# A change to a kernel

A Trainium2 kernel in raw Bass. Each change is traced through the code before it is run; then its result is given, and at the end why.

## The inputs

From the reference program:

~~~python
D_MODEL = 1024
BATCH = 1
SEQ = 256
DEPTH = 1
HEAD_DIM = 64
DIL_GROUPS = ((128, 1), (512, 4), (2048, 16))
N_DIL_GROUPS = 3
DIL_HEADS = 4
MOBA_HEADS = 8
MOBA_BLOCK = 256
MOBA_TOPK = 3
MOBA_Q_CHUNK = 16
N_SELF_HEADS = N_DIL_GROUPS * DIL_HEADS + MOBA_HEADS
REL_BUCKETS = 32
REL_MAX_DIST = 2048
N_MEM = 256
CROSS_HEADS = 4
CROSS_HEAD_DIM = 128
PEER_HEADS = 8
PEER_N_KEYS = 128
PEER_N_EXPERTS = PEER_N_KEYS * PEER_N_KEYS
PEER_KEY_DIM = 256
PEER_TOPK = 16
PEER_TOKEN_CHUNK = 128
RMS_EPS = 1e-6
NEG_INF = -1e30
DIL_WIDTH = N_DIL_GROUPS * 3 * DIL_HEADS * HEAD_DIM
MOBA_WIDTH = 3 * MOBA_HEADS * HEAD_DIM
GATE_WIDTH = 2 * D_MODEL
IN_COLS = DIL_WIDTH + MOBA_WIDTH + GATE_WIDTH
kernel_name = 'hybrid_dilated_moba_peer_layer'
_drawn_inputs = setup_inputs
def setup_inputs(seed: int = 0) -> dict:
    key = jax.random.key(seed)
    ks = jax.random.split(key, 20)
    f32 = jnp.float32
    D = D_MODEL
    def nrm(k, shape, scale):
        return jax.random.normal(k, shape, f32) * scale
    def gain(k, shape):
        return 1.0 + 0.05 * jax.random.normal(k, shape, f32)
    wa = DIL_HEADS * HEAD_DIM
    wb = MOBA_HEADS * HEAD_DIM
    wc = CROSS_HEADS * CROSS_HEAD_DIM
    return {
        'x': nrm(ks[0], (BATCH, SEQ, D), 1.0),
        'mem': nrm(ks[1], (BATCH, N_MEM, D), 1.0),
        'rel_bias': nrm(ks[2], (REL_BUCKETS, N_SELF_HEADS), 0.5),
        'g_mix': gain(ks[3], (DEPTH, D)),
        'w_in': nrm(ks[4], (DEPTH, D, IN_COLS), D ** -0.5),
        'b_gate': nrm(ks[5], (DEPTH, GATE_WIDTH), 0.02),
        'w_branch_a': nrm(ks[6], (DEPTH, wa, D), wa ** -0.5),
        'w_branch_b': nrm(ks[7], (DEPTH, wb, D), wb ** -0.5),
        'w_out': nrm(ks[8], (DEPTH, D, D), D ** -0.5),
        'g_cross': gain(ks[9], (DEPTH, D)),
        'g_mem': gain(ks[10], (DEPTH, D)),
        'w_q_cross': nrm(ks[11], (DEPTH, D, wc), D ** -0.5),
        'w_kv_cross': nrm(ks[12], (DEPTH, D, 2 * wc), D ** -0.5),
        'w_o_cross': nrm(ks[13], (DEPTH, wc, D), wc ** -0.5),
        'g_ffn': gain(ks[14], (DEPTH, D)),
        'w_q_peer': nrm(ks[15], (DEPTH, D, PEER_HEADS * PEER_KEY_DIM), D ** -0.5),
        'peer_sub_keys': nrm(ks[16], (DEPTH, 2, PEER_N_KEYS, PEER_KEY_DIM // 2), (PEER_KEY_DIM // 2) ** -0.5),
        'peer_u': nrm(ks[17], (DEPTH, PEER_N_EXPERTS, D), D ** -0.5),
        'peer_v': nrm(ks[18], (DEPTH, PEER_N_EXPERTS, D), 0.5),
        'g_final': gain(ks[19], (D,)),
    }
def setup_inputs(seed=0):
    import zlib
    import numpy as np
    out = dict(_drawn_inputs(seed))
    spreads = {}
    factors = {'b_gate': 5.849, 'g_cross': 2.932}
    for name, (base, spread) in spreads.items():
        noise = np.random.default_rng([zlib.crc32(name.encode()), seed]).standard_normal(out[name].shape)
        drawn = base * np.exp(spread * noise) if base else spread * noise
        out[name] = jnp.asarray(drawn.astype(out[name].dtype))
    for name, factor in factors.items():
        out[name] = (out[name] * factor).astype(out[name].dtype)
    return out
~~~

## The kernel

This version passes the check below. Parts that the changes do not touch are left out, as marked.

~~~python
from contextlib import ExitStack
import numpy as np
import concourse.bass as bass
from concourse import mybir
ALU = mybir.AluOpType
ACT = mybir.ActivationFunctionType
AX = mybir.AxisListType
F32 = mybir.dt.float32
F32R = mybir.dt.float32r
U32 = mybir.dt.uint32
BF16 = mybir.dt.bfloat16
F16 = mybir.dt.float16
P = 128
D = 1024
S = 256
TILES = S // P
CHUNKS = D // P
HEAD_DIM = 64
DIL_HEADS, DIL_GROUPS = 4, 3
# ... lines 20 to 22 left out
CROSS_HEADS, CROSS_DIM = 4, 128
PEER_HEADS, PEER_KEYS, TOPK = 8, 128, 16
EPS = 1e-6
MASKED = -1e30
LINE = 383
LINE_PAD = 384
LINE_COPIES = 16
LINE_AFTER = "qkv4"
BIAS_BEHIND = [f"qkv{5 + a}" for a in range(P // LINE_COPIES)]
MEM_AFTER = "qkv3"
MEM_NORM_AT = 4
PAIR_ROWS = [(0, 1, 16), (1, 1, 8), (2, 1, 5), (3, 1, 4), (4, 1, 3), (5, 3, 2), (8, 8, 1)]
PAIRS = sum(n * w for _, n, w in PAIR_ROWS)
BEST_ROWS = [(0, 1, 0, 8), (1, 1, 0, 4), (2, 2, 0, 2), (4, 4, 0, 1)]
OTHER_ROWS = [(0, 1, 8, 8), (1, 1, 4, 4), (2, 1, 2, 3), (3, 1, 2, 2), (4, 1, 1, 2), (5, 3, 1, 1), (8, 8, 0, 1)]
BEST_PAIRS = sum(n * w for _, n, _, w in BEST_ROWS)
PANEL = 2048
GATE_ORDER = [0, 1, 2, 5, 6, 7, 3, 4]
PANELS = ([f"qkv{j}" for j in range(15)] + [f"gate{j}" for j in GATE_ORDER]
          + ["branch_a", "branch_b0", "branch_b1", "kv0", "kv1"] + [f"out{j}" for j in range(4)] + ["kv2", "kv3"]
          + [f"qcross{j}" for j in range(2)] + [f"ocross{j}" for j in range(2)]
          + [f"qpeer{j}" for j in range(PEER_HEADS)])
RAW_RING = 2
SPLIT_RING = 3
RING = 8
GROUP = 2
DIAGS = 4
UNITS = TILES * PEER_HEADS
SLOTS = UNITS * TOPK
GROUPS = SLOTS // GROUP
BUFFERS = 17
SINGLES_FROM = 10
HALVED = 2
OWN_PLACE_OVER = 2
QUERIES_FIRST = 3
BLOCKS = 24
GATHERED_KEYS = PEER_KEYS - BLOCKS
GATHERED = GATHERED_KEYS * PEER_KEYS
EXPERTS = PEER_KEYS * PEER_KEYS
FIRST_SHARE, SECOND_SHARE = 1.0 / PEER_KEYS, (PEER_KEYS + 1.0) / EXPERTS
CHUNK = 16
LISTED = 2 * CHUNK
TOKEN_CHUNKS = S // CHUNK
PIECES = 2
TO_WHOLE = 1.5 * 2 ** 23
GATE_SCALE = 2.0 ** 14
ROUTE_STEPS = 15
WAITING_STEPS = (2, 3, 4, 7, 8, 9, 10, 13, 14)
RANK_STEPS_EARLY, RANK_STEPS_LATE = 9, 8
PICK_STEPS_EARLY, PICK_STEPS_LATE = 5, 4
def over_slots(unit, first, last):
    n = last - first + 1
    return {first + i: [(unit, k + 1) for k in range(ROUTE_STEPS * i // n, ROUTE_STEPS * (i + 1) // n)]
            for i in range(n)}
LATE_ROUTES = {8: 20, 3: 29, 4: 42, 9: 50, 5: 57, 10: 64, 6: 71, 7: 78, 11: 85, 12: 91, 13: 97, 14: 103, 15: 109}
EARLY_ROUTES = {1: (0, 8), 2: (9, 18)}
EARLY_ROUTED = len(EARLY_ROUTES)
ROUTED_AS = {unit: n for n, unit in enumerate([0] + list(EARLY_ROUTES) + list(LATE_ROUTES))}
LATE_STEPS = {1: 0, 2: 0, 3: 1, 4: 1, 6: 4, 7: 4, 8: 5, 9: 5, 10: 5, 12: 8, 13: 8, 14: 9}
ROUTE_AT = {}
for unit, between in EARLY_ROUTES.items():
    ROUTE_AT.update(over_slots(unit, *between))
GATES_AT = {10: 1, 19: 2}
SOFTMAX_BEHIND = {3: 1, 8: 2}
RANKS_BEHIND, TOP_BEHIND, ROWS_BEHIND = {}, {}, {}
for unit, begun in LATE_ROUTES.items():
    for step, at in LATE_STEPS.items():
        ROUTE_AT.setdefault(begun + at, []).append((unit, step))
    RANKS_BEHIND[(begun + 1) // GROUP] = unit
    TOP_BEHIND[(begun + 5) // GROUP] = unit
    ROWS_BEHIND[(begun + 9) // GROUP] = unit
    GATES_AT[begun + 10] = unit
# ... lines 95 to 105 stand in the diff
LISTS_BEHIND = {46: 0, 61: 1}
LISTS_AT = {97: 0, 127: 1}
COUNT_AT = 90
ONEHOT_AT = {}
# ... lines 110 to 126 stand in the diff
LAST_SPLIT = PANELS.index("qpeer2")
OWN_PLACE = SPLIT_RING
QUERY_UNITS = PEER_HEADS - QUERIES_FIRST
QUERY_SLOTS = QUERY_UNITS * TOPK
BANKS = 4
IN_Y = ("turn_mem0", "turn_cross0")
WARMING = 8
LOW_CUT = 1024
OVER_ARENA = {"qpeer0": 16384, "qpeer2": 18432, "qkv2": 12800}
LOADED_EARLY = {"qkv2": None, "qpeer0": None, "qpeer2": None, "qpeer5": 6, "qpeer6": 7, "qpeer7": 1}
EARLY_BEHIND = {"out1": "qpeer0", "kv0": "qpeer5", "kv1": "qpeer6", "kv2": "qpeer2", "qpeer4": "qpeer7"}
# ... lines 138 to 146 stand in the diff
    buffers, before = [], []
    for n in range(SLOTS):
        waiting = [b for b in waiting if not GIVEN_FROM.get(b, SLOTS) <= n < BACK.get(b, SLOTS)]
        b = JOINS[n] if n in JOINS else waiting.pop(0)
        waiting.append(b)
        buffers.append(b)
        before.append(user.get(b))
        user[b] = n
    return buffers, before
BUFFER_OF_SLOT, SLOT_BEFORE = ring_order()
LAST_IN = {b: max(n for n, other in enumerate(BUFFER_OF_SLOT[:BACK.get(b, SLOTS)]) if other == b) for b in GIVEN_FROM}
PLACE_OF = {"ocross1": OWN_PLACE, "qpeer0": PANELS.index("qcross0") % SPLIT_RING,
            "qpeer1": PANELS.index("qcross1") % SPLIT_RING}
LAST_PLACE = PANELS.index("ocross0") % SPLIT_RING
PANEL_BEFORE = {"qpeer0": "qcross0", "qpeer1": "qcross1", "qpeer2": "ocross0"}
def split_place(n):
    if PANELS[n] in PLACE_OF:
        return PLACE_OF[PANELS[n]]
    return n % SPLIT_RING if n < LAST_SPLIT else LAST_PLACE
def place_free_behind(n):
    name = PANELS[n]
    if name == "ocross1":
        return "turn_cross3"
    before = PANEL_BEFORE.get(name, PANELS[n - SPLIT_RING if n < LAST_SPLIT else n - 1])
    return last_product_of_panel(before)
def self_softmax_heads(r):
    if r < DIL_HEADS:
        return [g * DIL_HEADS + r for g in range(DIL_GROUPS)]
    return [DIL_HEADS * DIL_GROUPS + r - DIL_HEADS]
def self_slots(r):
    if r < DIL_HEADS:
        return [r * DIL_GROUPS + g for g in range(DIL_GROUPS)]
    return [DIL_HEADS * DIL_GROUPS + r - DIL_HEADS]
GATE_AFTER_SCORES = {0: 0, 1: 1, 3: 2, 5: 5, 7: 6, 9: 7, 11: 3}
GATE_AFTER_TURN = {5: 4}
IN_QUERIES = (0, 1)
def product_order():
    order = []
    def add(name, engine):
        order.append((name, engine))
    for c in range(4):
        add(f"turn_mix{c}", "both")
    for j in range(15):
        add(f"qkv{j}", "act")
        if j == 0:
            add("line", "dve")
            add("keys", "act")
    for r in range(SOFTMAXES):
        for s in self_slots(r):
            add(f"score{s}", "dve")
        if r in GATE_AFTER_SCORES:
            add(f"gate{GATE_AFTER_SCORES[r]}", "act")
    for r in range(SOFTMAXES + 1):
        if r < SOFTMAXES:
            for s in self_slots(r):
                add(f"probs_t{s}", ("act", "dve")[s % 2])
        if r in GATE_AFTER_TURN:
            add(f"gate{GATE_AFTER_TURN[r]}", "act")
        if r >= 1:
            add(f"self_o{r - 1}", "both")
    for c in range(4):
        add(f"turn_mem{c}", "both")
    for branch in "AB":
        for c in range(4):
            add(f"branch{branch}{c}", "dve")
    add("kv0", "act")
    add("kv1", "act")
    for j in range(4):
        add(f"out{j}", "dve")
    add("kv2", "act")
    for c in range(4):
        add(f"turn_cross{c}", "both")
    add("kv3", "act")
# ... lines 220 to 256 left out
    for i in range(GROUPS):
# ... lines 258 to 264 left out
        for b, part in UP_BEHIND.get(i, ()):
            if b % 2 and part == UP_PARTS - 1:
                add(f"up{b // 2}", "act")
        if i in LISTS_BEHIND:
            add(f"lists{LISTS_BEHIND[i]}", "dve")
        if i in GATHER_GATES_BEHIND:
            add(f"token_gates{GATHER_GATES_BEHIND[i]}", "dve")
# ... lines 272 to 278 left out
    before = [other for other, _ in PRODUCTS[:PLACE[name]] if BANK_OF[other] == BANK_OF[name]]
# ... lines 280 to 290 left out
def build(nc, x_in, mem_in, rel_bias, panels, keys_in, experts, up_in, gain_cols, gain_rows, ident_in,
          onehot_in, mask_in, iota_in, count_in, out):
    with ExitStack() as ctx:
# ... lines 294 to 313 left out
        gates_even = sb("gates_even", [P, PIECES, BLOCKS, LISTED], F16)
        used = PEER_KEYS * CHUNK // 2 + PIECES * BLOCKS * LISTED // 2
# ... lines 316 to 420 left out
        part_of_list = BLOCKS * LISTED // 2
        gates_odd = behind_gain[:, 0:PIECES * part_of_list].bitcast(F16).rearrange(
            "p (a b t) -> p a b t", a=PIECES, b=BLOCKS)
        in_block, block_rows = (behind_crossed[:, at:at + part_of_list].bitcast(F16).rearrange(
            "p (b t) -> p b t", b=BLOCKS) for at in (0, part_of_list))
# ... lines 426 to 428 left out
        in_block_acts = given[:, 0:BLOCKS * S].rearrange("p (b t) -> p b t", b=BLOCKS)
        onehots = [given[:, at:at + PEER_KEYS * CHUNK // 2].bitcast(F16).rearrange("p (e t) -> p e t", e=PEER_KEYS)
                   for at in (8 * D, 9 * D)]
        tables = [x[:, 0, :], x[:, 1, :]] + [given[:, at:at + D] for at in (6 * D, 7 * D)]
# ... lines 433 to 537 left out
        table_in = [sem(f"table_in{i}") for i in range(len(tables))]
# ... lines 539 to 555 left out
        first_sq_ready = sem("first_sq_ready")
        last_root_ready = sem("last_root_ready")
        last_rstd_ready = sem("last_rstd_ready")
        scaled_by_gain = sem("scaled_by_gain")
        last_scaled = sem("last_scaled")
        out_done = sem("out_done")
        def bank(name):
            return y[:, 0, 0:512] if name in IN_Y else ps[:, BANK_OF[name], :]
        NORM = {"mix": 0, "mem": 1, "cross": 2, "final": 3}
        FFN = 4
        SMALL = 5
        def gate_pair(j):
            if j in IN_QUERIES:
                return qpT[:, j, :, :]
            return gates[:, 2 * j:2 * j + 2, :]
        def merged(c):
            return gates[:, c:c + 2, :]
        def late_scores(h, n):
            return y[:, 1, h * S:(h + n) * S]
        def late_o(i):
            return c_probs[:, i, 0:S].rearrange("p (k c) -> p k c", k=2)
        def wait_apart(eng, semaphore, value):
            eng.wait_ge(semaphore, value)
            eng.nop(nofuse=True)
        block = ctx.enter_context(nc.Block())
        @block.sync
        def _(sp):
            def load_panel(n):
                i = RAW_LOADED.index(PANELS[n])
                if i >= RAW_RING:
                    sp.wait_ge(w_lo_ready, PANELS.index(RAW_LOADED[i - RAW_RING]) + 1)
                if i == RAW_RING:
                    sp.wait_ge(first_low_ready, 1)
                sp.dma_start(raw_panel(n), panels[n]).then_inc(panel_in[i % RAW_RING], 16)
            for t in range(TILES):
                sp.dma_start(x[:, t, :], x_in[0, t * P:(t + 1) * P, :]).then_inc(x_loaded[t], 16)
            sp.dma_start(ident[:], ident_in).then_inc(first_in, 16)
            sp.dma_start(gains[:], gain_cols).then_inc(first_in, 16)
            load_panel(0)
            load_panel(1)
            sp.dma_start(iota[:], iota_in).then_inc(small_in, 16)
            sp.dma_start(rel_sb[0:rel_bias.shape[0]], rel_bias).then_inc(small_in, 16)
            sp.dma_start(onehot[0:rel_bias.shape[0]], onehot_in).then_inc(small_in, 16)
            sp.dma_start(line_mask[0:SELF_HEADS], mask_in).then_inc(small_in, 16)
            sp.dma_start(keys_rows, keys_in.rearrange("p k c -> k p c")).then_inc(small_in, 16)
            sp.dma_start(raw_panel(PANELS.index("qkv2")), panels[PANELS.index("qkv2")]).then_inc(early_in["qkv2"], 16)
            for n, name in enumerate(PANELS):
                if n < RAW_RING:
                    continue
                if name not in LOADED_EARLY:
                    load_panel(n)
                if name == MEM_AFTER:
                    sp.dma_start(mem_rows, mem_in.rearrange("b (t p) d -> p (b t) d", p=P)).then_inc(mem_loaded, 16)
                if name in EARLY_BEHIND:
                    early = EARLY_BEHIND[name]
                    last_use = "cross_o1_1" if early == "qpeer7" else f"probs_t{SELF_HEADS - 1}"
                    sp.wait_ge(product_ready, PLACE[last_use] + 1)
                    sp.dma_start(raw_panel(PANELS.index(early)), panels[PANELS.index(early)]
                                 ).then_inc(early_in[early], 16)
                if name == LINE_AFTER:
                    sp.wait_ge(taken["dve"], taken_count("line"))
                    sp.dma_start(line_dram.ap().rearrange("q h c -> h q c"),
                                 line[0:SELF_HEADS].unsqueeze(1).to_broadcast([SELF_HEADS, LINE_COPIES, LINE_PAD])
                                 ).then_inc(line_out, 16)
                if name == "qpeer1":
                    sp.wait_ge(w_lo_ready, PANELS.index("qpeer0") + 1)
                    sp.dma_start(g_ffn_row, gain_rows[0:1].to_broadcast([P, D])).then_inc(rows_in, 16)
            sp.wait_ge(product_ready, PLACE["qpeer4"] + 1)
            sp.dma_start(g_final_row, gain_rows[1:2].to_broadcast([P, D])).then_inc(final_row_in, 16)
            sp.wait_ge(ffn_sq_ready, 2 * TILES)
            for j in range(2 * BLOCKS):
                i = j % len(tables)
# ... lines 628 to 634 stand in the diff
                    sp.wait_ge(product_ready, PLACE[f"up{before // 2}"] + 1)
                elif before >= 0:
                    sp.wait_ge(table_used, before // 2 + 1 if before < BLOCKS else before - BLOCKS // 2 + 1)
                first = GATHERED + (j - BLOCKS) * P
                table = up_in[j] if j < BLOCKS else experts[first:first + P, D:2 * D]
                sp.dma_start(tables[i], table).then_inc(table_in[i], 16)
            for n, (t, half) in enumerate(((0, 0), (0, 1), (1, 1))):
                sp.wait_ge(final_ready, n + 1)
                cols = slice(half * 512, (half + 1) * 512)
                sp.dma_start(out[0, t * P:(t + 1) * P, cols], x[:, t, cols]).then_inc(out_done, 16)
            sp.wait_ge(out_done, 16 * 2 * TILES)
        @block.tensor
        def _(pe):
            def begin(name):
                before = product_before(name)
                if before:
                    pe.wait_ge(taken[TAKER[before]], taken_count(before))
                return bank(name)
            def panel(name):
                n = PANELS.index(name)
                pe.wait_ge(w_lo_ready, n + 1)
                return split_parts(n)
            def split_product(dst, stationary, moving, first, last):
                pe.matmul(dst, stationary[0], moving[0], start=first, stop=False)
                pe.matmul(dst, stationary[0], moving[1], start=False, stop=False)
                return pe.matmul(dst, stationary[1], moving[0], start=False, stop=last)
            def cut(pair, *index):
                return tuple(part[index] for part in pair)
            def turn(stage, xn):
                pe.wait_ge(xn_ready, NORM[stage] + 1)
                for c in range(4):
                    b = begin(f"turn_{stage}{c}")
                    for k in range(2):
                        for t in range(TILES):
                            mm = pe.transpose(b[:, k * S + t * P:k * S + (t + 1) * P],
                                              xn[:, t, (2 * c + k) * P:(2 * c + k + 1) * P], ident[:])
                    mm.then_inc(product_ready, 1)
            def channels_by_tokens(name, acts_t):
                w = panel(name)
                b = begin(name)
                for blk in range(2):
                    for k in range(CHUNKS):
                        at = k * S + blk * P
                        mm = split_product(b[:, blk * S:(blk + 1) * S], cut(w, slice(None), slice(at, at + P)),
                                           cut(acts_t, slice(None), k, slice(None)), k == 0, k == CHUNKS - 1)
                mm.then_inc(product_ready, 1)
            def half_query(h, blk):
                name = f"qpeer{h}"
                if name in LOADED_EARLY:
                    pe.wait_ge(early_in[name], 16)
                else:
                    i = RAW_LOADED.index(name)
                    pe.wait_ge(panel_in[i % RAW_RING], 16 * (i // RAW_RING + 1))
                w = raw_panel(PANELS.index(name))
                b = bank(name) if blk else begin(name)
                all_taken("row_turn1_1")
                for k in range(CHUNKS):
                    at = k * S + blk * P
                    mm = pe.matmul(b[:, blk * S:(blk + 1) * S], w[:, at:at + P], rowsT[:, k, :],
                                   start=(k == 0), stop=(k == CHUNKS - 1))
                if blk:
                    mm.then_inc(product_ready, 1)
            def tokens_by_channels(name, acts_t):
                w = panel(name)
                b = begin(name)
                for t in range(TILES):
                    for k in range(CHUNKS):
                        mm = split_product(b[:, t * S:(t + 1) * S],
                                           cut(acts_t, slice(None), k, slice(t * P, (t + 1) * P)),
                                           cut(w, slice(None), slice(k * S, (k + 1) * S)), k == 0, k == CHUNKS - 1)
                mm.then_inc(product_ready, 1)
            def all_taken(name):
# ... lines 707 to 1016 left out
            def table(j):
                pe.wait_ge(table_in[j % len(tables)], 16 * (j // len(tables) + 1))
                return tables[j % len(tables)]
            def up_product(block, part_of_it):
                name = f"up{block // 2}"
                b = bank(name) if block % 2 or part_of_it else begin(name)
                up = table(block)
                chunks = CHUNKS // UP_PARTS
                for k in range(part_of_it * chunks, (part_of_it + 1) * chunks):
                    mm = pe.matmul(b[:, block % 2 * S:(block % 2 + 1) * S], up[:, k * P:(k + 1) * P], rowsT[:, k, :],
                                   start=(k == 0), stop=(k == CHUNKS - 1))
                if part_of_it == UP_PARTS - 1:
# ... lines 1029 to 1035 left out
            def token_gates(q):
                b = begin(f"token_gates{q}")
                pe.wait_ge(onehot_ready, q + 1)
                lists = (gates_even, gates_odd)[q // 2 % 2]
                sums = b[:, 0:CHUNK * BLOCKS].rearrange("p (b t) -> p b t", b=BLOCKS)
# ... lines 1041 to 1046 left out
            def weigh_block(block, t):
                if block == 0:
                    pe.wait_ge(taken["dve"], taken_count(f"token_gates{TOKEN_CHUNKS - 1}"))
                down = table(BLOCKS + block)
# ... lines 1051 to 1054 left out
                if t:
                    mm.then_inc(blocks_weighed if block == BLOCKS - 1 else table_used, 1)
            first_of_tile = 0
            last_unit = (UNITS - 1) * TOPK // GROUP
            for i in range(last_unit):
# ... lines 1060 to 1088 left out
                if i in GATHER_GATES_BEHIND:
                    token_gates(GATHER_GATES_BEHIND[i])
# ... lines 1091 to 1122 left out
        def _(act):
# ... lines 1124 to 1369 left out
            def take_crossed(t, half, used):
                act.wait_ge(slot_free, used)
                if t:
                    act.wait_ge(crossed_summed, t)
                nc.scalar.copy(crossed[:, half * 512:(half + 1) * 512], ps[:, half, :]).then_inc(crossed_out, 1)
            def take_row_turn(t):
                for half in range(2):
                    b = take(f"row_turn{t}_{half}")
                    took(nc.scalar.copy(rowsT[:, 4 * half:4 * half + 4, t * P:(t + 1) * P],
                                        b.rearrange("p (k c) -> p k c", k=4)))
            def cast_ranks(u):
                act.wait_ge(route_step, ranked_count(u))
                nc.scalar.activation(ranked[:, 1, 0, :], ranked_i[:, 0, :], ACT.Copy, scale=FIRST_SHARE)
                nc.scalar.activation(ranked[:, 1, 1, :], ranked_i[:, 1, :], ACT.Copy, scale=SECOND_SHARE
                                     ).then_inc(ranks_cast, 1)
            def cast_top(u):
                act.wait_ge(top_ready, ROUTED_AS[u] + 1)
                nc.scalar.copy(top_places[:], top_at[:]).then_inc(top_cast, 1)
                nc.scalar.activation(neg_top[:], top[:, 0:1], ACT.Copy, scale=-1.0).then_inc(top_negated, 1)
                act.wait_ge(top_negated, late_place(u))
            def cast_rows(u):
                act.wait_ge(pick_step, picked_count(u))
                nc.scalar.activation(expert_rows(u), expert_lists(u, u + 1), ACT.Copy, scale=-float(EXPERTS)
                                     ).then_inc(experts_ready, 1)
            def take_up(j):
                b = take(f"up{j}")
                if j % 4 == 0:
                    act.wait_ge(slot_free, LAST_IN[(14, 10, 12)[j // 4]] + 1)
                took(nc.scalar.activation(in_block_acts[:, 2 * j:2 * j + 2, :].rearrange("p a b -> p (a b)"), b,
                                          ACT.Gelu))
            def final_squares(t):
                nc.scalar.activation(x[:, t, :], y[:, t, :], ACT.Square,
                                     accum_out=sumsq[:, NORM["final"], t:t + 1]).then_inc(sumsq_ready, 1)
            def final_root(t):
                act.wait_ge(meansq_ready, NORM["final"] + t + 1)
                nc.scalar.activation(root[:, NORM["final"], t:t + 1], meansq[:, NORM["final"], t:t + 1],
                                     ACT.Sqrt).then_inc(root_ready, 1)
            for i in range((UNITS - 1) * TOPK // GROUP):
                weigh(i // (TOPK // GROUP), i % (TOPK // GROUP))
                if i in SOFTMAX_BEHIND:
                    expert_softmax(SOFTMAX_BEHIND[i])
                if i in ROWS_BEHIND:
                    cast_rows(ROWS_BEHIND[i])
                if i in RANKS_BEHIND:
                    cast_ranks(RANKS_BEHIND[i])
                if i in TOP_BEHIND:
                    cast_top(TOP_BEHIND[i])
                    expert_softmax(TOP_BEHIND[i])
                if i == 0:
                    take_query_tile(2, 0)
                    take_turned_query(2, 0)
                if i == 1:
                    take_scores_tile(2, 0)
                if i == 4:
                    take_query_tile(2, 1)
                if i == 5:
                    take_turned_query(2, 1)
                    scale_rows(1)
                if i == 6:
                    take_scores_tile(2, 1)
                if i - 3 in QUERY_BEHIND:
                    take_query(QUERY_BEHIND[i - 3])
                if i - 4 in QUERY_BEHIND:
                    take_scores(QUERY_BEHIND[i - 4])
                if i in TAKE_TURN_BEHIND:
                    take_row_turn(TAKE_TURN_BEHIND[i])
                if i in TAKE_UP_BEHIND:
                    take_up(TAKE_UP_BEHIND[i])
                if i == PEER_HEADS * TOPK // GROUP:
                    for half in range(2):
                        take_crossed(0, half, PEER_HEADS * TOPK)
                if i == SQUARED_BEHIND:
                    act.wait_ge(blocks_weighed, 1)
# ... lines 1443 to 1449 stand in the diff
            for s in range(SINGLES_FROM, TOPK):
                if s == TOPK - 1:
                    take_crossed(1, 1, UNITS * TOPK - PLAIN_LAST)
                act.wait_ge(last_dot, s - SINGLES_FROM + 1)
                nc.scalar.activation(acts[:, s:s + 1], dots[:, s:s + 1], ACT.Gelu).then_inc(last_act, 1)
            load_sqrt_table()
            act.wait_ge(first_half_summed, 1)
            nc.scalar.activation(last_squares[:, 0:512], y[:, 1, 0:512], ACT.Square, scale=D ** -0.5,
                                 accum_out=half_sq[:, 0:1]).then_inc(half_sq_ready, 1)
            act.wait_ge(slot_free, UNITS * TOPK)
            nc.scalar.activation(last_squares[:, 512:D], y[:, 1, 512:D], ACT.Square, scale=D ** -0.5,
                                 accum_out=half_sq[:, 1:2]).then_inc(half_sq_ready, 1)
            act.wait_ge(half_sq_ready, 2)
            act.wait_ge(first_sq_ready, 1)
            nc.scalar.activation(root[:, NORM["final"], 1:2], half_sq[:, 1:2], ACT.Sqrt, bias=half_sq[:, 2:3]
                                 ).then_inc(last_root_ready, 1)
            act.wait_ge(last_rstd_ready, 1)
            act.wait_ge(scaled_by_gain, 1)
            nc.scalar.activation(x[:, 1, 0:512], gained, ACT.Copy, scale=rstd[:, NORM["final"], 1:2]
                                 ).then_inc(last_scaled, 1)
            act.wait_ge(last_scaled, 1)
            act.dma_start(out[0, P:S, 0:512], x[:, 1, 0:512]).then_inc(out_done, 16)
        @block.vector
        def _(dve):
            def take(name):
                dve.wait_ge(product_ready, PLACE[name] + 1)
                return bank(name)
            def took(instruction):
                instruction.then_inc(taken["dve"], 1)
            split = [0]
            def split_panel(n):
                dve.wait_ge(w_hi_ready, n + 1)
                high, low = split_parts(n)
                nc.vector.tensor_tensor(low, raw_panel(n), high.bitcast(F32), ALU.subtract).then_inc(w_lo_ready, 1)
                split[0] += 1
            def pace(name):
                while split[0] <= min(PANELS.index(name) + 2, len(PANELS) - 1):
                    split_panel(split[0])
            def inverse_roots(stage):
                n = NORM[stage]
                dve.wait_ge(sumsq_ready, TILES * (n + 1))
                nc.vector.tensor_scalar(meansq[:, n, :], sumsq[:, n, :], 1.0 / D, EPS, ALU.mult, ALU.add
                                        ).then_inc(meansq_ready, 1)
                dve.wait_ge(root_ready, n + 1)
                nc.vector.reciprocal(rstd[:, n, :], root[:, n, :]).then_inc(rstd_ready, 1)
                dve.wait_ge(rstd_ready, n + 1)
            def normalise(stage, rows, xn):
                inverse_roots(stage)
                for t in range(TILES):
                    i = nc.vector.tensor_scalar(xn[:, t, :], rows[:, t, :], rstd[:, NORM[stage], t:t + 1], None,
                                                ALU.mult)
                i.then_inc(xn_ready, 1)
            def turned(stage, hi, lo, gain):
                for c in range(4):
                    b = take(f"turn_{stage}{c}")
                    dve.wait_ge(high_ready, high_count(f"turn_{stage}{c}"))
                    for k in range(2):
                        n = 2 * c + k
                        i = nc.vector.scalar_tensor_tensor(lo[:, n, :], b[:, k * S:(k + 1) * S],
                                                           gains[:, gain + n:gain + n + 1],
                                                           hi[:, n, :].bitcast(F32), ALU.mult, ALU.subtract)
                    took(i)
            inverse_roots("mix")
            dve.wait_ge(first_in, 32)
            for t in range(TILES):
                i = nc.vector.tensor_scalar(diag[:, t, :], ident[:], rstd[:, NORM["mix"], t:t + 1], None, ALU.mult)
            i.then_inc(xn_ready, 1)
            nc.vector.tensor_scalar(half_b[:], gains[:, 32:48], 0.5, None, ALU.mult).then_inc(half_b_ready, 1)
            for c in range(2):
                b = take(f"turn_mix{c}")
                for k in range(2):
                    n = CHUNKS + 2 * c + k
                    i = nc.vector.tensor_scalar(h_hi[:, 2 * c + k, :], b[:, k * S:(k + 1) * S], gains[:, n:n + 1],
# ... lines 1523 to 1888 left out
            def lay_block_rows():
                nc.vector.tensor_scalar(block_rows,
                                        count_row[:, 0:BLOCKS].unsqueeze(2).to_broadcast([P, BLOCKS, LISTED]),
# ... lines 1892 to 1910 left out
            def onehot(q):
                if q >= 2:
                    dve.wait_ge(product_ready, PLACE[f"token_gates{q - 2}"] + 1)
# ... lines 1914 to 1919 left out
            def listed_gates(q):
# ... lines 1921 to 1925 left out
                if k >= 2:
                    dve.wait_ge(product_ready, PLACE[f"token_gates{2 * k - 3}"] + 1)
                tokens = slice(k * LISTED, (k + 1) * LISTED)
                shape = [P, BLOCKS, LISTED]
                nc.vector.tensor_tensor(in_block, block_rows,
                                        row_of[:, tokens].unsqueeze(1).to_broadcast(shape), ALU.is_equal
                                        ).then_inc(onehot_step, 1)
                dve.wait_ge(onehot_step, k + 1)
                shape = [P, PIECES, BLOCKS, LISTED]
                nc.vector.tensor_tensor((gates_even, gates_odd)[k % 2][:], in_block.unsqueeze(1).to_broadcast(shape),
                                        gate_piece[:, :, tokens].unsqueeze(2).to_broadcast(shape), ALU.mult)
            def weigh_acts(q):
                if q == 0:
                    dve.wait_ge(taken["act"], taken_count(f"up{BLOCKS // 2 - 1}"))
                b = take(f"token_gates{q}")
                part_of_acts = in_block_acts[:, :, q * CHUNK:(q + 1) * CHUNK]
                took(nc.vector.scalar_tensor_tensor(part_of_acts, b[:, 0:CHUNK * BLOCKS].rearrange(
                    "p (b t) -> p b t", b=BLOCKS), 1.0 / GATE_SCALE, part_of_acts, ALU.mult, ALU.mult))
            def last_weight_diag(s):
                dve.wait_ge(last_act, s - SINGLES_FROM + 1)
                dve.wait_ge(slot_free, (UNITS - 1) * TOPK + s - DIAGS + 1)
                nc.vector.tensor_scalar(diag[:, s % DIAGS, :], ident[:], acts[:, s:s + 1],
                                        gathered_gates(UNITS - 1)[:, s:s + 1], ALU.mult, ALU.mult
                                        ).then_inc(last_diag, 1)
            route_best()
            route_others()
            split_panel(PANELS.index("qpeer2"))
            turned_rows(1)
            rows_mean(1)
            rows_rstd(1)
            gate_weights(0)
            dve.wait_ge(h_rows_ready, 1)
            def list_last_rows():
                choice_step(UNITS - 1, 0)
                for half in range(2):
                    nc.vector.tensor_scalar(last_rows_f[:, half, :], expert_lists(UNITS - 1, UNITS)[:, TOPK - HALVED:], -2.0 * EXPERTS,
                                            float(half), ALU.mult, ALU.add).then_inc(last_rows_step, 1)
                dve.wait_ge(last_rows_step, 2)
                nc.vector.tensor_copy(last_rows[:].rearrange("p a b -> p (a b)"),
                                      last_rows_f[:].rearrange("p a b -> p (a b)")).then_inc(last_rows_ready, 1)
            def final_mean(t):
                n = NORM["final"]
                dve.wait_ge(sumsq_ready, TILES * n + t + 1)
                nc.vector.tensor_scalar(meansq[:, n, t:t + 1], sumsq[:, n, t:t + 1], 1.0 / D, EPS, ALU.mult, ALU.add
                                        ).then_inc(meansq_ready, 1)
            def finish(t):
                n = NORM["final"]
                dve.wait_ge(root_ready, n + t + 1)
                nc.vector.reciprocal(rstd[:, n, t:t + 1], root[:, n, t:t + 1]).then_inc(rstd_ready, 1)
                dve.wait_ge(rstd_ready, n + t + 1)
                for half in range(2):
                    cols = slice(half * 512, (half + 1) * 512)
                    nc.vector.scalar_tensor_tensor(x[:, t, cols], y[:, t, cols], rstd[:, n, t:t + 1],
                                                   g_final_row[:, cols], ALU.mult, ALU.mult
                                                   ).then_inc(final_ready, 1)
            for n in range((UNITS - 1) * TOPK):
                if n == PEER_HEADS * TOPK:
                    dve.wait_ge(h_rows_ready, 2)
                dot(n)
                if n in GATES_AT:
                    gate_weights(GATES_AT[n])
                for u, k in ROUTE_AT.get(n, ()):
                    route_step_of(u, k)
                if n in LISTS_AT:
                    take_lists(LISTS_AT[n])
                if n == COUNT_AT:
                    lay_counts()
                if n in WEIGHTS_AT:
                    weigh_acts(WEIGHTS_AT[n])
                if n in ONEHOT_AT:
                    listed_gates(ONEHOT_AT[n])
                    onehot(ONEHOT_AT[n])
                if n == LAST_ROWS_AT:
                    list_last_rows()
# ... lines 2000 to 2008 stand in the diff
            last_weight_diag(TOPK - 1)
            n = NORM["final"]
            dve.wait_ge(half_sq_ready, 1)
            nc.vector.tensor_scalar(half_sq[:, 2:3], half_sq[:, 0:1], EPS, None, ALU.add
                                    ).then_inc(first_sq_ready, 1)
            nc.vector.tensor_tensor(gained, y[:, 1, 0:512], g_final_row[:, 0:512], ALU.mult
                                    ).then_inc(scaled_by_gain, 1)
            dve.wait_ge(last_root_ready, 1)
            nc.vector.reciprocal(rstd[:, n, 1:2], root[:, n, 1:2]).then_inc(last_rstd_ready, 1)
            dve.wait_ge(last_rstd_ready, 1)
            nc.vector.scalar_tensor_tensor(x[:, 1, 512:D], y[:, 1, 512:D], rstd[:, n, 1:2], g_final_row[:, 512:D],
                                           ALU.mult, ALU.mult).then_inc(final_ready, 1)
        @block.gpsimd
        def _(pool):
            nc.gpsimd.memset(spare[:], 1.0).then_inc(spare_set, 1)
            nc.gpsimd.memset(qpT[:, 0, 0, :], 1.0).then_inc(warm_set, 1)
            pool.wait_ge(w_hi_ready, 1)
            high, low = (p[:, LOW_CUT:] for p in split_parts(0))
            nc.gpsimd.tensor_tensor(low, raw_panel(0)[:, LOW_CUT:], high.bitcast(F32), ALU.subtract
                                    ).then_inc(first_low_ready, 1)
            for r in range(SOFTMAXES):
                pool.wait_ge(row_inv_ready, r + 1)
                s0, n = self_slots(r)[0], len(self_slots(r))
                for t in range(TILES):
                    pr = probs[:, s0:s0 + n, t * P:t * P + (t + 1) * P]
                    i = nc.gpsimd.tensor_scalar(pr, pr, row_inv[:, r, t:t + 1], None, ALU.mult)
                i.then_inc(probs_ready, 1)
            for j in range(8):
                pool.wait_ge(taken["act"], taken_count(f"gate{j}"))
                g = gate_pair(j)
                nc.gpsimd.tensor_scalar(g, g, 0.5, 0.5, ALU.mult, ALU.add).then_inc(gates_ready, 1)
            for c in range(4):
                pool.wait_ge(taken["dve"], taken_count(f"branchB{c}"))
                m = merged(2 * c)
                nc.gpsimd.tensor_tensor(m, m, gates[:, CHUNKS + 2 * c:CHUNKS + 2 * c + 2, :], ALU.add
                                        ).then_inc(merged_sum, 1)
            for c in range(4):
                pool.wait_ge(merged_hi, c + 1)
                nc.gpsimd.tensor_tensor(o_lo[:, 2 * c:2 * c + 2, :], merged(2 * c),
                                        o_hi[:, 2 * c:2 * c + 2, :].bitcast(F32), ALU.subtract
                                        ).then_inc(merged_ready, 1)
            for i in range(2):
                pool.wait_ge(taken["act"], taken_count(f"cross_o{i}_1"))
                pool.wait_ge(late_o_out, i + 1)
                nc.gpsimd.tensor_tensor(o_lo[:, 2 * i:2 * i + 2, P:S], late_o(i),
                                        o_hi[:, 2 * i:2 * i + 2, P:S].bitcast(F32), ALU.subtract
                                        ).then_inc(late_o_ready, 1)
            def issue(n):
                u, s = n // TOPK, n % TOPK
                nc.gpsimd.indirect_dma_start(
                    out=slot(n), out_offset=None, in_=experts,
                    in_offset=bass.IndirectOffsetOnAxis(ap=expert_rows(u)[:, s:s + 1], axis=0),
                    bounds_check=GATHERED - 1, oob_is_err=False,
                ).then_inc(slot_in[buffer_of(n)], 16)
            for n in range(SLOTS - HALVED):
                u, s = n // TOPK, n % TOPK
                if n == 0:
                    pool.wait_ge(late_o_ready, 2)
                    pool.wait_ge(first_experts_ready, 1)
                elif s == (TOPK // 2 if u == 0 else 0):
                    pool.wait_ge(experts_ready, ROUTED_AS[u] + 1)
                if n == OWN_PLACE_OVER:
                    pool.wait_ge(product_ready, PLACE["ocross1_1"] + 1)
                if n == FIRST_BUFFERS.index(10):
                    pool.wait_ge(product_ready, PLACE["qpeer0_1"] + 1)
                if n == FIRST_BUFFERS.index(12):
                    pool.wait_ge(product_ready, PLACE["qpeer1_1"] + 1)
                if n in BACK.values():
                    pool.wait_ge(product_ready, PLACE[JOINED_BEHIND[n]] + 1)
                elif n in JOINS:
                    over = [name for name in LOADED_EARLY if LOADED_EARLY[name] == JOINS[n]]
                    pool.wait_ge(product_ready, PLACE[over[0] if over else "qpeer2_1"] + 1)
# ... lines 2081 to 2123 left out
def shape_constants():
# ... lines 2125 to 2127 left out
    for at in range(LINE):
# ... lines 2129 to 2132 left out
        for head in range(SELF_HEADS):
            group = head // DIL_HEADS
            seen = (dist <= 128, dist % 4 == 0, dist % 16 == 0)[group] if group < DIL_GROUPS else True
# ... lines 2136 to 2142 left out
def kernel(**inputs):
# ... lines 2144 to 2159 left out
    up = peer_u[GATHERED:].reshape(BLOCKS, P, CHUNKS, P).transpose(0, 3, 2, 1).reshape(BLOCKS, P, D)
    arrays = {
        "x": a["x"], "mem": a["mem"], "rel_bias": a["rel_bias"], "panels": panels, "keys": a["peer_sub_keys"][0],
        "experts": np.concatenate([peer_u, peer_v], axis=1),
        "up": up,
# ... lines 2165 to 2176 left out
~~~

## The check

Each version is built for the chip and then run in the instruction-level simulator with its race detector on. The run must end, and the outputs must be finite and agree with the reference within bounds. A version can fail by a data race, a semaphore race, a deadlock, NaN or inf, wrong values, a read of memory that it has not written, or a refusal by the build. The simulator fills memory that was never written with NaN and refuses most reads of bytes that still belong to an earlier tile. The race detector takes semaphore waits and drains, with what follows from them, as order. Queue order serves between TensorE's matmuls and transposes, except in the row-tile case below; on another engine it does not order a compute instruction's write after an earlier compute instruction's read, whatever the distance. It also counts as data races, when nothing orders them, two engines on one PSUM bank and 32-partition quadrant, reads included; two matmuls from different row tiles of one tiling mode into one bank and quadrant; and two Pool instructions in which different Q7 cores both read or both write the same 16 partitions, the cores being counted from each operand's start partition. A wait on an engine's compute instruction covers its earlier compute instructions. Most reads of SBUF or PSUM bytes last written under another tensor's name are refused, padding included.

## Change 1, to the kernel above

~~~diff
--- before.py
+++ after.py
@@ -95,11 +95,11 @@
 LAST_ROWS_AT = LATE_ROUTES[UNITS - 1] + 12
 TURN_BEHIND = {7: 0, 9: 1}
 TAKE_TURN_BEHIND = {8: 0, 10: 1}
-UP_FROM, UP_TO = 34, 60
+UP_GROUPS = [i for i in range(27, 60) if i not in (32, 33, 46)]
 UP_PARTS = 1
 UP_BEHIND, TAKE_UP_BEHIND = {}, {}
 for n in range(UP_PARTS * BLOCKS):
-    group = UP_FROM + n * (UP_TO - UP_FROM) // (UP_PARTS * BLOCKS)
+    group = UP_GROUPS[n * len(UP_GROUPS) // (UP_PARTS * BLOCKS)]
     UP_BEHIND.setdefault(group, []).append((n // UP_PARTS, n % UP_PARTS))
     if n % (2 * UP_PARTS) == 2 * UP_PARTS - 1:
         TAKE_UP_BEHIND[group + 1] = n // (2 * UP_PARTS)
@@ -110,17 +110,17 @@
 GATHER_GATES_BEHIND = {}
 WEIGHTS_AT = {}
 for q in range(TOKEN_CHUNKS):
-    begun = 118 + 4 * q
+    begun = 118 + 7 * q // 2
     ONEHOT_AT[begun] = q
     GATHER_GATES_BEHIND[(begun + 2) // GROUP] = q
     WEIGHTS_AT[begun + 6] = q
-DOWN_FROM, DOWN_TO = 94, 117
+DOWN_FROM, DOWN_TO = 89, 119
 DOWN_BEHIND = {}
 for b in range(BLOCKS):
     for t in range(TILES):
         group = DOWN_FROM + (TILES * b + t) * (DOWN_TO - DOWN_FROM) // (TILES * BLOCKS)
         DOWN_BEHIND.setdefault(group, []).append((b, t))
-SQUARED_BEHIND = 118
+SQUARED_BEHIND = 119
 PLAIN_LAST = 2
 PLAIN_GROUPS = (PEER_HEADS * TOPK // GROUP,)
 QUERY_BEHIND = {10: 3, 15: 4, 20: 5, 25: 6, 32: 7}
@@ -138,9 +138,9 @@
 RAW_LOADED = [name for name in PANELS if name not in LOADED_EARLY]
 FIRST_BUFFERS = [0, 5, 8, 2, 3, 4, 9, 10, 11, 12]
 PRODUCT_BUFFER = 13
-JOINS = {22: 14, 24: 15, 58: 6, 67: 7, 79: 1, 134: 16, 194: 11}
-JOINED_BEHIND = {134: f"up{BLOCKS // 2 - 1}", 194: f"token_gates{TOKEN_CHUNKS - 1}"}
-GIVEN_FROM = {15: 67, 14: 70, 10: 86, 11: 102, 12: 104}
+JOINS = {22: 14, 24: 15, 58: 6, 67: 7, 79: 1, 134: 16, 186: 11}
+JOINED_BEHIND = {134: f"up{BLOCKS // 2 - 1}", 186: f"token_gates{TOKEN_CHUNKS - 1}"}
+GIVEN_FROM = {15: 50, 14: 52, 10: 74, 11: 108, 12: 94}
 BACK = {JOINS[n]: n for n in JOINED_BEHIND}
 def ring_order():
     waiting, user = list(FIRST_BUFFERS), {}
@@ -628,7 +628,7 @@
                 before = j - len(tables)
                 if j == TILES:
                     sp.wait_ge(slot_free, LAST_IN[15] + 1)
-                if j == len(tables):
+                if j == 2 * len(tables):
                     sp.wait_ge(taken["act"], taken_count(f"key_score{PEER_HEADS - 1}"))
                     sp.dma_start(count_row[:], count_in.to_broadcast([P, PEER_KEYS])).then_inc(count_in_place, 16)
                 if 0 <= before < BLOCKS and before % 2:
@@ -1443,7 +1443,7 @@
                     final_squares(0)
             for g in range(SINGLES_FROM // GROUP):
                 weigh(UNITS - 1, g)
-                if g == 0:
+                if g == 1:
                     final_root(0)
                 if g == 2:
                     take_crossed(1, 0, (UNITS - 1) * TOPK)
@@ -2000,9 +2000,9 @@
             dve.wait_ge(final_row_in, 16)
             for s in range(TOPK):
                 dot((UNITS - 1) * TOPK + s)
-                if s == 0:
+                if s == 2:
                     final_mean(0)
-                if s == 4:
+                if s == 6:
                     finish(0)
                 if s > SINGLES_FROM:
                     last_weight_diag(s - 1)
~~~

### Trace

**Step 1. The hunks in order.**
- `UP_GROUPS`: moves the 24 up blocks to groups 27–59, skipping 32, 33 and 46. It touches product order, product banks, `product_ready`, `taken["act"]` and `tables`.
- `begun = 118 + 7 * q // 2`: moves the one-hots, `token_gates` and `weigh_acts`.
- `DOWN_FROM, DOWN_TO = 89, 119`, `SQUARED_BEHIND = 119`: move the down products and the tile 0 squares.
- `JOINS`, `JOINED_BEHIND`, `GIVEN_FROM`: buffer 11 returns at slot 186; 15, 14, 10, 12 leave earlier, 11 later.
- `j == 2 * len(tables)`: the load of `count_row` moves from table 4 to table 8.
- `final_root(0)` moves to g = 1; `final_mean(0)` to s = 2; `finish(0)` to s = 6.

**Step 2. Up schedule by hand.** The list has 33 − 3 = 30 groups, and the index is n·30//24. Blocks 0–3 fall in 27, 28, 29, 30; blocks 4–7 in 34–37; blocks 8–11 in 39–42; 12, 13 in 44, 45; 14, 15 in 47, 48; 16–19 in 50–53; 20–23 in 55–58. The takes are up0 at 29, up1 at 31, up2 at 36, up4 at 41, up8 at 52, up11 at 59. No index leaves the list.

**Step 3. Do the act takes stay in product order?** `take_query` runs at i = h's group + 3 and `take_scores` at + 4, both ahead of `take_up` within an iteration. Head 6 (25) gives 28 and 29; up0 is taken at 29, after the scores. Head 7 (32) gives 35 and 36; up2 is taken at 36, again after. Before the change block 0 sat at 34, block 1 at 35 and up0 was taken at 36, beside head 7. The new pairs 27/28 and 34/35 keep that distance of two groups from a query. Lists 0 at group 46 falls between up6 (44, 45) and up7 (47, 48), not inside a pair. The lines that place the scores and choose the banks are left out. From the printed takes the order agrees.

Could `begin` of an up block hang? At group 27 it may need a take at act iteration 28. That iteration's diagonals reuse slots 52 and 53 if the ring of `DIAGS = 4` applies, and those are freed by group 26. No cycle appears.

**Step 4. Buffers handed over.** `take_up` waits `LAST_IN[(14, 10, 12)[j // 4]] + 1`. Buffer 14 leaves at 52, so the wait is for at most 52, groups through 25, while act stands at 29. Buffer 10 leaves at 74: at most groups through 36, with act at 41. Buffer 12 leaves at 94: groups through 46, with act at 52. For tables 2 and 3, SP waits `LAST_IN[15] + 1`, at most 50, groups through 24; block 2 needs its table at 29. Every wait can be met. The filter in `ring_order` removes each of these four buffers (14, 10, 12, 15) from its given slot on, so no later gather lands there.

Ring size: 10 at first, 12 from slot 24, 10 from 52, 11 at 58, 12 at 67, 11 at 74, 12 at 79, 11 at 94, 10 at 108, 11 at 134, 12 at 186. At least ten slots stay in rotation.

**Step 5. Returns.** Slot 134 waits for up11, produced in group 58, which needs slots 116 and 117. Slot 186 waits for `token_gates15`. For q = 15, `begun` is 118 + 52 = 170, so its group is 86, slots 172 and 173. Both waits lie behind slots already issued. The last one-hot reader is that product, so the gather into buffer 11 follows it. `BACK` takes 186 from the same dictionary, and `LAST_IN[11]` is cut at that slot; it is at most 107, well ahead of the one-hot at DVE slot 118. The one-hot's own wait is left out.

**Step 6. Token gates.** `begun` runs 118, 121, 125, 128, 132, … 167, 170; groups run 60, 61, 63, 65, 67, 68, 70, … 84, 86; weights run 124, 127, 131, 134, … 173, 176. No two q share a group or a slot.

Does group 61 clash with `LISTS_BEHIND` 61? The order adds `lists1` and then `token_gates1`. DVE at n = 127 runs `take_lists` before `weigh_acts`, so takes go gates 0 (124), lists 1, gates 1: the product order. The tensor queue's call for lists is in an unprinted line, so its place beside `token_gates` cannot be read.

If two banks alternate, gates 1 in group 61 waits for gates 0 taken after dot 124. Slot 124 reuses a slot about ten earlier, near group 57, so DVE gets there. Gates 2 in group 63 would wait for lists 1 at 127; that also comes.

Buffer reuse: `listed_gates` k = 4 at n = 146 waits for gates 5, group 68; k = 7 at 167 waits for gates 11, group 79. `onehot(15)` at 170 waits for gates 13, group 82. Each lies behind DVE's dots. Tokens of tile 1 begin with q = 8 at 146, after `LISTS_AT` 127.

**Step 7. Table stream and count row.** Does SP block on itself? With j = 7 the wait is up1, group 30, and then it waits for key score 7, taken by act at 36. The tensor engine needs table 7 only at group 37 and table 8 at 39. All tables through 7 are issued before the count wait, so groups up to 38 run and the score is reached. Keeping the load at j = 4 would have withheld table 4 from group 34; the move avoids that.
The count load is issued soon after act iteration 36, and `COUNT_AT` is slot 90, group 45. The wait inside `lay_counts` is left out. Table 8 then waits `table_used` 3, block 4.

**Step 8. Down products.** The 48 products use 89 + m·30//48: first 89, m = 24 at 104, last 118. Block 0 waits for gates 15 taken at DVE slot 176, and group 89 holds slots 178 and 179. `blocks_weighed` rises in group 118. Act asks for it at i = 119, inside the loop's 120 iterations. The square of `y[:, 0, :]` then overwrites `x[:, 0, :]`, table 0, whose last user, block 20, precedes that increment on the tensor engine.

**Step 9. Tail.** Act at g = 1 needs dots 2 and 3, then `meansq_ready`. DVE gives that at s = 2, after the squares from act 119. `finish(0)` at s = 6 waits for the root from g = 1. No circle. The counts stay 4 and 4 for `NORM["final"] + 1`.

PSUM: the Trainium skill says two engines must not touch one bank and quadrant at once. Act reads y tile 0 only after `blocks_weighed`, with the tensor engine then on tile 1, in other banks.

**Step 10. Weighing.** No printed line fails. The riskiest new access is the early overwriting of buffers 14, 10, 12 and 15, closed by the `LAST_IN` waits. What remains is unseen: the tensor-side order at group 61, the bank choice, and any late overlay that relies on a fixed ring position. The shifts of the up blocks follow the old spacing around queries and lists 0. The forecast is a pass.

Verdict before the run: it passes the check (chance of passing: 77 in 100).

### Result

The version passed the check. It also gave the right result on a Trainium2 chip.

## Why change 1 passed

A near version deadlocked:

~~~text
DeadlockException: Deadlock detected!
simulate(): machine quiescent with 57 timeline(s) still parked — deadlock:
  core 0 I-165: parked on SemWait { wait: SyncWait { sync_type: semaphore, id: 122, ant_name: Some("taken_act"), wait_mode: sem_ge_imm, wait_value: Some(84), wait_reg: None }, receive_overhead_ns: 0 }
  core 0 I-3324: parked on SemWait { wait: SyncWait { sync_type: semaphore, id: 192, ant_name: Some("table_in0"), wait_mode: sem_ge_imm, wait_value: Some(32), wait_reg: None }, receive_overhead_ns: 29 }
[cut]
~~~

From that version to this one:

~~~diff
--- before.py
+++ after.py
@@ -629,5 +629,5 @@
                 if j == TILES:
                     sp.wait_ge(slot_free, LAST_IN[15] + 1)
-                if j == len(tables):
+                if j == 2 * len(tables):
                     sp.wait_ge(taken["act"], taken_count(f"key_score{PEER_HEADS - 1}"))
                     sp.dma_start(count_row[:], count_in.to_broadcast([P, PEER_KEYS])).then_inc(count_in_place, 16)
~~~

The place most easily broken is the table stream on the SP queue. `UP_GROUPS` moves block 4 from group 38 (34 + 4·26//24) to group 34. SP holds its later loads behind `sp.wait_ge(taken["act"], taken_count(f"key_score{PEER_HEADS - 1}"))`. Head 7 is queued behind group 32, and `if i - 4 in QUERY_BEHIND` makes act take its scores at iteration 36.

In the near version that wait stands at `j == len(tables)`, ahead of table 4. The message shows a wait for `taken_act` at 84, likely SP's count wait. It also shows one for `table_in0` at 32, which is `16 * (j // len(tables) + 1)` for j = 4, likely the tensor engine in block 4. The tensor engine then cannot reach key score 7, act cannot take it, and SP never issues table 4.

With `if j == 2 * len(tables):`, SP issues tables 4 to 7 first. Table 8 is needed only at group 39, past act's 36, so the circle is open. The printed code gives this rule: a queue's blocking wait must not precede a load that the awaited event needs. In the earlier kernel, block 4 at group 38 protected the old position. The simulator run and the chip run both passed.

The trace in hindsight. Step 7 decided it: it says that keeping the load at j = 4 "would have withheld table 4 from group 34", and the near version parks on `table_in0` at 32, which is table 4. Recounted: 30 up groups, block 4 at 34, block 7 at 37, block 8 at 39, the last token gates in group 86, the last down product in group 118.

Steps 3, 5, 6 and 7 each met left-out lines: the placing of the scores and the bank choice, the one-hot's wait, the lists call on the tensor queue, and the wait inside `lay_counts`. The pass settles those for this version. Step 10 named the buffer handovers as riskiest, although the demonstrated danger was the count wait of step 7.

To carry over. When products that consume a load stream move earlier, check every wait that stands on the loading queue between those loads: the awaited event must be reachable with only the loads issued before that wait.
